# A change to a kernel

A Trainium2 kernel in raw Bass. Each change is traced through the code before it is run; then its result is given, and at the end why.

## The inputs

From the reference program:

~~~python
D_MODEL = 1024
BATCH = 1
SEQ = 512
DEPTH = 1
PLE_DIM = 256
HEAD_DIM = 64
D_CONF = 3 * D_MODEL // 8
D_SHORT = 3 * D_MODEL // 8
D_POOL = D_MODEL - D_CONF - D_SHORT
D_IN = 2 * D_CONF + 3 * D_SHORT + D_POOL
IN_SPLITS = tuple(int(v) for v in np.cumsum([D_CONF, D_CONF, D_SHORT, D_SHORT, D_SHORT]))
CONF_KERNEL = 31
SHORT_KERNEL = 3
POOL_WINDOWS = (2, 4, 8, 16)
N_POOL_GROUPS = len(POOL_WINDOWS)
POOL_GROUP = D_POOL // N_POOL_GROUPS
N_EXPERTS = 32
TOP_K = 4
D_EXPERT = D_MODEL
SWIGLU_LIMIT = 7.0
SWIGLU_ALPHA = 1.702
MOE_BLOCK = 128
LN_EPS = 1e-5
DEEPNORM_ALPHA = float((2 * DEPTH) ** 0.25)
DEEPNORM_BETA = float((8 * DEPTH) ** -0.25)
CTX_LEN = 256
GRID_W = 64
CHUNK = 64
EPS = 1e-6
A_HEADS = 8
A_DK = 128
A_DV = 128
A_CONV = 3
B_HEADS = 8
B_DK = 128
B_DV = 128
P_HEADS = 8
P_NKEYS = 128
P_EXPERTS = P_NKEYS * P_NKEYS
P_TOPK = 16
P_DQ = 128
P_BLOCK = 128
A_QKV = A_HEADS * (2 * A_DK + A_DV)
A_GATE = A_HEADS * A_DV
A_AB = 4 * A_HEADS
def setup_inputs(seed=0):
    out = dict(first_inputs(seed))
    for name, value in second_inputs(seed + 1).items():
        if name != "x":
            out[name + "_2"] = value
    return out
def setup_inputs(seed=0):
    import zlib
    import numpy as np
    out = dict(_drawn_inputs(seed))
    spreads = {}
    factors = {'conv_a_b': 3.426,
     'ln_a_b': 4.742,
     'router_b': 3.22,
     'b_gate_up': 8.0,
     'b_down': 6.585,
     'ln2_b': 2.712,
     'ctx_2': 6.857,
     'c_ctx_2': 8.0,
     'b_ada_2': 4.49,
     'norm1_w_2': 8.0,
     'a_log_2': 3.041,
     'gdn_norm_w_2': 8.0,
     'lb_logits_2': 8.0,
     'hg_norm_w_2': 8.0,
     'norm2_w_2': 8.0,
     'w_query_2': 8.0,
     'sub_keys_2': 8.0,
     'expert_u_2': 8.0,
     'expert_v_2': 8.0,
     'final_norm_w_2': 2.96}
    for name, (base, spread) in spreads.items():
        noise = np.random.default_rng([zlib.crc32(name.encode()), seed]).standard_normal(out[name].shape)
        drawn = base * np.exp(spread * noise) if base else spread * noise
        out[name] = __import__('jax').numpy.asarray(drawn.astype(out[name].dtype))
    for name, factor in factors.items():
        out[name] = (out[name] * factor).astype(out[name].dtype)
    return out
~~~

## The kernel

This version passes the check below. Parts that the changes do not touch are left out, as marked.

~~~python
from contextlib import ExitStack
import concourse.bass as bass
import numpy as np
from concourse import mybir
F32 = mybir.dt.float32
F32R = mybir.dt.float32r
U32 = mybir.dt.uint32
I32 = mybir.dt.int32
ACT = mybir.ActivationFunctionType
ALU = mybir.AluOpType
AX = mybir.AxisListType
P = 128
D = 1024
DC = D // P
# ... lines 15 to 22 left out
        self.eng, self.sem = eng, sem
        self.base, self.i, self.per, self.n = 0, 0, 0, 0
# ... lines 25 to 34 left out
        o.base, o.n = o.base + o.n, 0
# ... lines 36 to 49 left out
        o.base, o.i, o.per, o.n = o.base + n * o.per, 0, 0, 0
def need(eng, sem, value):
    if not isinstance(value, int) or value > 0:
        eng.wait_ge(sem, value)
# ... lines 54 to 60 left out
class Scope:
# ... lines 62 to 70 left out
    def sb(self, name, shape, dt=F32):
        return self.ctx.enter_context(self.nc.sbuf_tensor(f"{self.phase}_{name}", shape, dt))
    def ps(self, name, shape):
        return self.ctx.enter_context(self.nc.psum_tensor(f"{self.phase}_{name}", shape, F32))
    def sem(self, name):
        self.sems.append(self.nc.alloc_semaphore(f"{self.phase}_{name}"))
        return self.sems[-1]
    def block(self):
        return self.ctx.enter_context(self.nc.Block())
class Projection:
# ... lines 81 to 94 left out
    def loads(self, eng, after=None):
# ... lines 96 to 104 left out
    def multiply(self, pe):
        def body(i):
            for n in range(self.SLOTS):
                if self.split:
                    pe.wait_ge(self.low_made, i * self.SLOTS + n + 1)
                else:
                    pe.wait_ge(self.loaded[n], 16 * (i + 1))
                need(pe, self.taken, i * self.SLOTS + n - 1)
                for c in range(self.chunks):
                    for part, (out, x) in enumerate(zip(self.psum[n % 2], self.moving(c))):
                        flags = dict(start=c == 0, stop=c == self.chunks - 1)
                        if self.split:
                            last = split_matmul(pe, out, (self.high[:, n, c], self.low[:, n, c]), x, **flags)
                        else:
                            last = pe.matmul(out, self.slots[:, n, c], x, **flags)
                last.then_inc(self.products, 1)
        rounds(pe, self.tiles // self.SLOTS, body)
# ... lines 122 to 129 left out
    def take(self, eng, copy):
        def body(i):
            for n in range(self.SLOTS):
                eng.wait_ge(self.products, i * self.SLOTS + n + 1)
                copy(i, n, self.psum[n % 2]).then_inc(self.taken, 1)
        rounds(eng, self.tiles // self.SLOTS, body)
class Marks:
    def __init__(self, sem, names):
        self.sem, self.names, self.done, self.waited = sem, names, 0, {}
# ... lines 139 to 143 left out
    def after(self, eng, name, h):
        value = h * len(self.names) + self.names.index(name) + 1
        if h >= 0 and value > self.waited.get(eng.engine, 0):
            self.waited[eng.engine] = value
            eng.wait_ge(self.sem, value)
class Steps:
    def __init__(self, sem, names):
        self.sem, self.names, self.at = sem, names, 0
# ... lines 152 to 156 left out
    def after(self, eng, name, i):
        here = i is ROUND["now"] or isinstance(i, int) and i == ROUND["now"]
        count = self.names.index(name) + 1
        reach = count if here else count - len(self.names)
        if reach <= ROUND["waited"].get(id(self), -10 ** 6) or isinstance(i, int) and i < 0:
            return
        ROUND["waited"][id(self)] = reach
        eng.wait_ge(self.sem, i * len(self.names) + count)
# ... lines 165 to 171 left out
ADA_COLS, ADA_FIRST, ADA_ALL = 512, 4, 12
class Modulation:
    def __init__(self, s, w, blocks, bank, turn, silu_c, mod, b_ada, two, ready):
        self.w, self.blocks, self.bank, self.turn, self.ready = w, blocks, bank, turn, ready
        self.silu_c, self.mod, self.b_ada, self.two = silu_c, mod, b_ada, two
        self.slots = [s.sb(f"ada_w{n}", [P, DC, ADA_COLS]) for n in range(2)]
        self.rows = s.sb("ada_rows", [2, len(blocks), ADA_COLS])
        self.loaded = [s.sem(f"ada_w_loaded{n}") for n in range(2)]
        self.products, self.taken, self.turned, self.added = (s.sem(f"ada_{n}") for n in ("products", "taken", "turned", "added"))
    def load(self, sp, i):
        need(sp, self.products, i - 1)
        sp.dma_start(self.slots[i % 2][:], self.w[self.blocks[i]]).then_inc(self.loaded[i % 2], 16)
    def multiply(self, pe, i):
        pe.wait_ge(self.ready, 1)
        pe.wait_ge(self.loaded[i % 2], 16 * (i // 2 + 1))
        need(pe, self.taken, i)
        for c in range(DC):
            last = pe.matmul(self.bank[0:2, :], self.silu_c[:, c], self.slots[i % 2][:, c], start=c == 0, stop=c == DC - 1)
        last.then_inc(self.products, 1)
    def take(self, act, i):
        act.wait_ge(self.products, i + 1)
        act.activation(self.rows[:, i], self.bank[0:2, :], ACT.Copy).then_inc(self.taken, 1)
    def turn_all(self, pe):
        pe.wait_ge(self.taken, len(self.blocks))
        for i in range(len(self.blocks)):
            for j in range(ADA_COLS // P):
                n = i * ADA_COLS // P + j
                last = pe.transpose(self.turn[:, 2 * n:2 * n + 2], self.rows[:, i, j * P:(j + 1) * P], self.two[0:2, :])
        last.then_inc(self.turned, 1)
    def add(self, v):
        n = len(self.blocks) * ADA_COLS // P
        v.wait_ge(self.turned, 1)
        v.tensor_tensor(self.mod[:], self.turn[:, 0:2 * n].rearrange("p (n q) -> p n q", q=2),
                        self.b_ada[:].unsqueeze(2).to_broadcast([P, n, 2]), ALU.add).then_inc(self.added, 1)
def mixer_phase(nc, d):
    ORDER = (0, 3, 1, 4, 2, 5, 15, 16, 9, 12, 10, 13, 11, 14, 6, 7, 8)
    SLOTS = 4
    with Scope(nc, "mix") as s:
# ... lines 210 to 227 left out
        two, eps = s.sb("two", [P, 2]), s.sb("eps", [P, 1])
        cs = s.sb("cs", [P, 2, DC])
        silu_c = s.sb("silu_c", [P, DC, 2])
        mod = s.sb("mod", [P, ADA_FIRST * 4, 2])
        b_ada = s.sb("b_ada", [P, ADA_FIRST * 4])
# ... lines 233 to 235 left out
        bank = [s.ps(f"bank{n}", [P, SEQ]) for n in range(8)]
# ... lines 237 to 243 left out
        ada = Modulation(s, d["w_ada_2"], range(ADA_FIRST), bank[6], bank[7], silu_c, mod, b_ada, two, silu_made)
# ... lines 245 to 249 left out
        def _(v):
# ... lines 251 to 282 left out
            for g, w in enumerate(WINDOWS):
# ... lines 284 to 289 left out
                scaled = o.mark(v.tensor_scalar(sq[part, m], psums[part, m, dst, body], 1.0 / w, None, ALU.mult))
                tap(2, 17 + 4 * g)
                tap(2, 18 + 4 * g)
                v.wait_ge(dve, scaled)
# ... lines 294 to 337 left out
        def _(sp):
# ... lines 339 to 357 left out
            sp.wait_ge(ada.added, 1)
            sp.dma_start(d["mod"][:, 0:ADA_FIRST * 4], mod[:]).then_inc(mod_stored, 16)
# ... lines 360 to 362 left out
        def _(pool):
# ... lines 364 to 374 left out
            pool.memset(eps[:], LN_EPS).then_inc(zeroed, 1)
            pool.memset(two[:], 0.0).then_inc(zeroed, 1)
# ... lines 377 to 385 left out
            pool.affine_select(out=two[:], in_=two[:], compare_op=ALU.not_equal, fill=1.0, base=0,
                               pattern=[[-1, 2]], channel_multiplier=1).then_inc(zeroed, 1)
# ... lines 388 to 396 left out
        def _(pe):
# ... lines 398 to 423 left out
            def mean_of(c):
                pe.wait_ge(dve, at["added"] + c + 1)
                return pe.matmul(bank[2][:], ones_d[:], z[:, c], start=c == 0, stop=c == DC - 1)
            for n in range(DC):
                pe.wait_ge(out_loaded[n % SLOTS], 16 * (n // SLOTS + 1))
                if n > 1:
                    pe.wait_ge(dve, at["added"] + n - 1)
# ... lines 431 to 447 left out
        def _(act):
# ... lines 449 to 455 left out
            def root(bank, sem):
                act.activation(stat[:, 0], bank, ACT.Ln, bias=eps[:]).then_inc(sem, 1)
                act.wait_ge(sem, 1)
                act.activation(stat[:, 1], stat[:, 0], ACT.Exp, scale=-0.5).then_inc(sem, 1)
            for n in range(IN):
                evict(n)
                if n == 6:
                    act.wait_ge(loads, 16 * SMALL)
                    act.activation(silu_c[:], cs[:].rearrange("p q c -> p c q"), ACT.Silu).then_inc(silu_made, 1)
# ... lines 465 to 491 left out
def route_phase(nc, d):
    with Scope(nc, "route") as s:
# ... lines 494 to 503 left out
        before = s.sb("before", [P, P])
# ... lines 505 to 531 left out
        gbank = [s.ps(f"gate_bank{n}", [P, 512]) for n in range(2)]
        pbank = [s.ps(f"proj_bank{n}", [P, 512]) for n in range(2)]
# ... lines 534 to 617 left out
        def _(sp):
            sp.dma_start(hT[:], d["hT"].rearrange("(c p) t -> p c t", p=P)).then_inc(h_loaded, 16)
            sp.dma_start(rw[:], d["router_w"]).then_inc(r_loaded, 16)
            sp.dma_start(rb[:], d["router_b"].to_broadcast([P, EXPERTS])).then_inc(r_loaded, 16)
# ... lines 622 to 633 left out
        def _(pool):
# ... lines 635 to 637 left out
            pool.iota(lane[:], [[1, EXPERTS]], base=0, channel_multiplier=0,
                      allow_small_or_imprecise_dtypes=True).then_inc(built, 1)
            pool.iota(lo_base[:], [[P, EXPERTS]], base=0, channel_multiplier=0,
                      allow_small_or_imprecise_dtypes=True).then_inc(built, 1)
            pool.iota(blocks[:], [[1, SPILL]], base=0, channel_multiplier=0,
                      allow_small_or_imprecise_dtypes=True).then_inc(built, 1)
            pool.wait_ge(consts, 2)
            pool.affine_select(out=ident[:], in_=ident[:], compare_op=ALU.not_equal, fill=1.0, base=0,
                               pattern=[[-1, P]], channel_multiplier=1).then_inc(consts, 1)
            pool.affine_select(out=before[:], in_=before[:], compare_op=ALU.is_gt, fill=0.0, base=0,
                               pattern=[[1, P]], channel_multiplier=-1).then_inc(consts, 1)
# ... lines 649 to 707 left out
def expert_phase(nc, d):
    UNIT = 2 * D
    with Scope(nc, "moe") as s:
# ... lines 711 to 726 left out
        gu = [[s.ps(f"gate_bank{h}", [P, 512]), s.ps(f"up_bank{h}", [P, 512])] for h in range(HALVES)]
        down = [s.ps(f"down_bank{q}", [P, 512]) for q in range(2)]
        swap = [s.ps(f"swap_bank{q}", [P, 512]) for q in range(2)]
# ... lines 730 to 738 left out
        made, bias_cut = s.sem("consts_made"), s.sem("bias_cut")
# ... lines 740 to 804 left out
        def _(pool):
            pool.memset(ident[:], 0.0).then_inc(made, 1)
            pool.wait_ge(made, 1)
            pool.affine_select(out=ident[:], in_=ident[:], compare_op=ALU.not_equal, fill=1.0, base=0,
                               pattern=[[-1, P]], channel_multiplier=1).then_inc(made, 1)
# ... lines 810 to 905 left out
        def _(act):
# ... lines 907 to 922 left out
            def swished(i, h):
                act.wait_ge(gate_made, 2 * i + (h + 1))
                need(act, act_made, 2 * (i - 1) + (h + 1))
                act.activation(swish[:, h], gate[:, h], ACT.Silu, scale=SWISH).then_inc(swish_made, 1)
# ... lines 927 to 1070 left out
def combine_phase(nc, d):
    with Scope(nc, "combine") as s:
# ... lines 1073 to 1082 left out
        xT = s.sb("xT", [P, DC, SEQ + CTX])
        sq = s.sb("sq", [P, 2, SEQ + CTX])
# ... lines 1085 to 1094 stand in the diff
        sumx, sumc = s.ps("sum_tokens", [P, SEQ]), s.ps("sum_context", [P, CTX])
        small, rest_loaded, ctx_loaded, dest_loaded = (s.sem(n) for n in (
            "small_loaded", "rest_loaded", "context_loaded", "dest_loaded"))
# ... lines 1098 to 1106 stand in the diff
        @block.vector
        def _(v):
            o = Order(v, dve)
            v.wait_ge(small, 64)
            o.link(v.tensor_scalar(scale[:], mod[:, DC:2 * DC], 1.0, None, ALU.add))
# ... lines 1112 to 1133 left out
                                ALU.mult, ALU.add).then_inc(taken, 1)
            v.wait_ge(rooted, 4)
# ... lines 1136 to 1142 stand in the diff
            sp.dma_start(acc[:], d["rest"].rearrange("(t p) c -> p t c", p=P)).then_inc(rest_loaded, 16)
            sp.dma_start(gates[:], d["gates"]).then_inc(small, 16)
            sp.dma_start(ln2[:], d["ln2"]).then_inc(small, 16)
# ... lines 1146 to 1174 stand in the diff
            for t in range(TT):
                for k in range(TOP):
                    pool.indirect_dma_start(out=got[:, t, k], out_offset=None, in_=d["expert_rows"],
# ... lines 1178 to 1186 stand in the diff
                for t in range(TT):
                    last = pe.transpose(bank[c % 2][:, t * P:(t + 1) * P], acc[:, t, c * P:(c + 1) * P], ident[:])
                last.then_inc(swapped, 1)
            for c in range(DC):
# ... lines 1191 to 1210 stand in the diff
                act.activation(sq[:, c % 2], xT[:, c], ACT.Square).then_inc(squared, 1)
            act.wait_ge(swapped, 2 * DC)
            act.activation(root[:, 0:SEQ], sumx[:], ACT.Ln, scale=1.0 / D, bias=eps[:]).then_inc(rooted, 1)
            act.activation(root[:, SEQ:], sumc[:], ACT.Ln, scale=1.0 / D, bias=eps[:]).then_inc(rooted, 1)
            act.wait_ge(rooted, 3)
            act.activation(root[:], root[:], ACT.Exp, scale=-0.5).then_inc(rooted, 1)
            for c in range(DC):
# ... lines 1218 to 1225 stand in the diff
BOTH, ONLY = 5 * HEADS, 6 * HEADS
Z_K, Z_V, Z_FF, Z_FB, Z_I, Z_Q, Z_GA, Z_QB, Z_GB, Z_MA, Z_MB = (HEADS * n for n in range(11))
# ... lines 1228 to 1230 left out
def input_phase(nc, d):
    with Scope(nc, "zin") as s:
# ... lines 1233 to 1238 left out
        bank = [[s.ps(f"tokens{n}", [P, SEQ]), s.ps(f"context{n}", [P, CTX])] for n in range(2)]
        abank = s.ps("ab_bank", [P, TOK // P, AB])
# ... lines 1241 to 1243 left out
        both = Projection(s, "both", d["w_in_2"], 0, BOTH, lambda c: [(hi[:, c, part], lo[:, c, part]) for part in (slice(0, SEQ), slice(SEQ, TOK))],
                          [[b[0][:], b[1][:]] for b in bank], split=True)
        only = Projection(s, "only", d["w_in_2"], BOTH, ONLY, lambda c: [(hi[:, c, 0:SEQ], lo[:, c, 0:SEQ])], [[b[0][:]] for b in bank], split=True)
# ... lines 1247 to 1278 left out
        def _(pe):
# ... lines 1280 to 1286 left out
            both.multiply(pe)
            pe.wait_ge(both.taken, BOTH)
            only.multiply(pe)
# ... lines 1290 to 1309 left out
NB = TOK // P
# ... lines 1311 to 1323 left out
def delta_phase(nc, d):
# ... lines 1325 to 1328 left out
    with Scope(nc, "gdn") as s:
# ... lines 1330 to 1359 left out
        eps = s.sb("eps", [P, 1])
        t_bank, ut_bank = s.ps("t_bank", [P, 4, P]), s.ps("ut_bank", [P, 4, P])
        u_bank = [s.ps(f"u_bank{n}", [P, 4, P]) for n in range(2)]
        out, chain, pre_banks = s.ps("out", [P, SEQ]), s.ps("chain", [P, 4, P]), s.ps("pre_banks", [P, 8, P])
# ... lines 1364 to 1366 left out
        small, made, stored, pre_v, pre_a, pre_t, grow_stored = (s.sem(n) for n in (
            "small_loaded", "made", "stored", "setup_dve", "setup_act", "setup_pe", "grow_stored"))
# ... lines 1369 to 1394 left out
        b3 = lambda a, n=NB: a.unsqueeze(1).to_broadcast([P, n, P])
        c3 = lambda a, n=NB: a.unsqueeze(2).to_broadcast([P, n, P])
# ... lines 1397 to 1400 left out
        def level_mask(r, l, g):
            if g == 1:
                return lv[:, r:r + 2, l].unsqueeze(2).to_broadcast([P, 2, 2, P]).bitcast(U32)
            return lv[:, r + g // 2, l].unsqueeze(1).to_broadcast([P, 4, P]).bitcast(U32)
        head = lambda h: 0 <= h < HEADS
# ... lines 1406 to 1408 left out
        def _(sp):
            for dst, src in ((ab[:], d["ab"]), (alog[:], d["a_log_2"].to_broadcast([P, 2 * HEADS])),
                             (dtb[:], d["dt_bias_2"].to_broadcast([P, 2 * HEADS])), (cw[:], d["conv_w_2"]),
# ... lines 1412 to 1422 left out
            def load_grow(h):
                VP.after(sp, "dif_b", h - 1)
                AM.after(sp, "er_b", h - 1)
                for r in dirs:
                    sp.dma_start(grow[r][:].rearrange("p b t -> p (b t)"),
                                 d["grow"][h + r * HEADS:h + r * HEADS + 1, :].to_broadcast([P, TOK])).then_inc(loaded["grow"], 16)
# ... lines 1429 to 1450 left out
        def _(pool):
# ... lines 1452 to 1458 left out
            pool.affine_select(out=ident[:], in_=ident[:], compare_op=ALU.not_equal, fill=1.0, base=0,
                               pattern=[[-1, P]], channel_multiplier=1).then_inc(made, 1)
            for r, sign in enumerate((1, -1)):
                pool.affine_select(out=seen[r][:], in_=seen[r][:], compare_op=ALU.is_ge, fill=0.0, base=0,
                                   pattern=[[sign, P]], channel_multiplier=-sign).then_inc(made, 1)
                pool.affine_select(out=hide[r][:], in_=hide[r][:], compare_op=ALU.is_gt, fill=BIG, base=0,
                                   pattern=[[-sign, P]], channel_multiplier=sign).then_inc(made, 1)
                pool.affine_select(out=hidet[r][:], in_=hidet[r][:], compare_op=ALU.is_ge, fill=-BIG, base=0,
                                   pattern=[[sign, P]], channel_multiplier=-sign).then_inc(made, 1)
# ... lines 1468 to 1471 left out
            pool.memset(eps[:], RMS_EPS).then_inc(made, 1)
        @block.scalar
        def _(act):
# ... lines 1475 to 1488 left out
            def silu(h, n):
# ... lines 1490 to 1495 left out
                AP.mark(f"s{n}", h, act.activation(z[:], c[:], ACT.Silu))
# ... lines 1497 to 1500 left out
            def root_k(h):
                TP.after(act, "sumk", h)
                AP.mark("lnk", h, act.activation(rk[:], pre_flat[:, 0:WIDE], ACT.Ln, bias=eps[:]))
                AP.after(act, "lnk", h)
                AP.mark("rk", h, act.activation(rk[:], rk[:], ACT.Exp, scale=-0.5))
            def root_q(h):
                TP.after(act, "sumq", h)
                AP.mark("lnq", h, act.activation(rq[:], pre_flat[:, 0:SEQ], ACT.Ln, bias=eps[:]))
                AP.after(act, "lnq", h)
                AP.mark("rq", h, act.activation(rq[:], rq[:], ACT.Exp, scale=-0.5))
            def take(name, h, dst, n=NB):
                TP.after(act, {"ktok": "tk", "vtok": "tv", "mt_f": "tm_f", "mt_b": "tm_b"}.get(name, name), h)
                if name == "kk":
                    VP.after(act, "kkb_b", h - 1)
                elif name == "kq":
                    VM.after(act, "pt_b", h - 1)
                elif name == "vtok":
                    VM.after(act, "vb_b", h - 1)
                elif name == "ktok":
                    VM.after(act, "kd_b", h - 2)
                else:
                    TL.after(act, f"t{LAST}_2", h - 2)
                    VP.after(act, f"xta_{name[-1]}", h - 2)
                AP.mark(name, h, act.activation(dst, pre_banks[:, 0:n], ACT.Copy))
# ... lines 1525 to 1547 left out
            def gates(h):
                act.wait_ge(loaded["g"], 16 * (h + 1))
                VE.after(act, "o2", h - 1)
                AS.mark("gate", h, act.activation(gate[:], zg[:], ACT.Silu))
# ... lines 1552 to 1555 left out
            def root_out(h):
                TE.after(act, "sumsq", h)
                AE.mark("lno", h, act.activation(ro[:], pre_flat[:, 0:SEQ], ACT.Ln, bias=eps[:], scale=1.0 / P))
                AE.after(act, "lno", h)
                AE.mark("ro", h, act.activation(ro[:], ro[:], ACT.Exp, scale=-0.5))
            for p in PERIODS:
                n, lev, ahead = p + 1, head(p), head(p + 1)
                for l in LV:
# ... lines 1564 to 1574 left out
                    if l == 5 and ahead:
                        take("kq", n, kq[:], NBX)
# ... lines 1577 to 1585 left out
                    if l == 4 and ahead:
                        take("ktok", n, ktok[n % 2][:])
                    if l == 5 and ahead:
                        take("vtok", n, vtok[:])
                    if l == 6 and ahead:
                        take("mt_f", n, mt[n % 2][:, half(0)])
# ... lines 1592 to 1599 left out
                    if l == 4 and ahead:
                        take("kk", n, kk[:])
                        decay(n, 0)
                    if l == 6 and ahead:
                        take("mt_b", n, mt[n % 2][:, half(1)])
# ... lines 1605 to 1782 left out
        def _(ve):
            s_ = Order(ve, pre_v)
            ve.wait_ge(small, 96)
            s_.link(ve.tensor_tensor(sp1[:], ab[:, :, 0:2 * HEADS], dtb[:].unsqueeze(1).to_broadcast([P, NB, 2 * HEADS]), ALU.add))
# ... lines 1787 to 1791 left out
            s_.link(ve.tensor_tensor(sp1[:], sp1[:], alog[:].unsqueeze(1).to_broadcast([P, NB, 2 * HEADS]), ALU.mult))
# ... lines 1793 to 2004 left out
def scan_phase(nc, d):
# ... lines 2006 to 2012 left out
    with Scope(nc, "gla") as s:
# ... lines 2014 to 2028 left out
        lbl = s.sb("lb_logits", [P, 2, HEADS])
        lb, oml, lbm1 = (s.sb(n, [P, HEADS]) for n in ("lb", "oml", "lbm1"))
# ... lines 2031 to 2040 stand in the diff
        VG = Marks(s.sem("dve_gates"), ["k_f", "k_b"] + [f"{n}_{r}" for r in R for n in ("bc", "dm", "dl")])
        VS = Marks(s.sem("dve_scan"), [f"{n}_{r}" for r in R for n in ("kd", "ke", "qe")]
                   + [n for r in R for n in [f"pt_{r}", f"qd_{r}"] + steps(r)])
        VE = Marks(s.sem("dve_end"), ["o1", "o2"])
        AG = Marks(s.sem("act_gates"), ["sg_f", "sg_b", "q", "lf_f", "lf_b", "v0", "v1"])
# ... lines 2046 to 2055 left out
        head = lambda h: 0 <= h < HEADS
        PERIODS = range(-1, HEADS + 2)
        @block.sync
        def _(sp):
            sp.dma_start(lbl[:], d["lb_logits_2"]).then_inc(small, 16)
            sp.dma_start(nw[:], d["hg_norm_w_2"]).then_inc(small, 16)
            def load_f(h):
                for r in dirs:
                    AG.after(sp, f"sg_{R[r]}", h - 1)
                    sp.dma_start(fz[r][:], d["zT"][h + (Z_FF, Z_FB)[r]]).then_inc(loaded[f"f{r}"], 16)
            def load_qi(h):
                AG.after(sp, "q", h - 1)
                sp.dma_start(qz[:], d["zT"][h + Z_QB, :, 0:SEQ]).then_inc(loaded["q"], 16)
                TG.after(sp, "tv1", h - 1)
                sp.dma_start(iz[:], d["zT"][h + Z_I]).then_inc(loaded["i"], 16)
# ... lines 2071 to 2079 stand in the diff
                    sp.dma_start(d["obT"][p - 2], o2[:]).then_inc(stored, 16)
# ... lines 2081 to 2088 stand in the diff
            pool.memset(ident[:], 0.0).then_inc(made, 1)
            pool.memset(ones[:], 1.0 / P).then_inc(made, 1)
# ... lines 2091 to 2093 left out
            pool.memset(eps[:], RMS_EPS).then_inc(made, 1)
            pool.wait_ge(made, 6)
            pool.affine_select(out=ident[:], in_=ident[:], compare_op=ALU.not_equal, fill=1.0, base=0,
                               pattern=[[-1, P]], channel_multiplier=1).then_inc(made, 1)
            pool.memset(keep[:].rearrange("p (c n) -> p c n", n=CHUNK)[:, :, 0:1], 0.0).then_inc(made, 1)
            for r, sign in enumerate((1, -1)):
                pool.affine_select(out=mask[r][:], in_=mask[r][:], compare_op=ALU.is_ge, fill=0.0, base=0,
                                   pattern=[[sign, P]], channel_multiplier=-sign).then_inc(made, 1)
# ... lines 2102 to 2109 left out
            pool.wait_ge(gates_cleared, 16 * PEER_KEYS // 4)
        @block.scalar
# ... lines 2112 to 2117 stand in the diff
                    act.wait_ge(loaded[f"f{r}"], 16 * (h + 1))
                    VG.after(act, f"k_{R[r]}", h - 1)
                    AG.after(act, f"lf_{R[r]}", h - 1)
                    AG.mark(f"sg_{R[r]}", h, act.activation(sg[r][:], fz[r][:], ACT.Sigmoid))
                act.wait_ge(loaded["q"], 16 * (h + 1))
                VS.after(act, "qd_b", h - 2)
                AG.mark("q", h, act.activation(q[h % 2][:], qz[:], ACT.Silu))
            def values(h):
                TO.after(act, "out", h - 2)
                for n, (a, b) in enumerate(spans):
                    TG.after(act, f"tv{n}", h)
                    AG.mark(f"v{n}", h, act.activation(v[h % 2][:, a:b], tr[n][:, 0:b - a], ACT.Copy))
            def logs(h):
                act.wait_ge(lbs, 3)
                for r in dirs:
                    VG.after(act, f"bc_{R[r]}", h - 1)
                    AG.after(act, f"sg_{R[r]}", h)
                    AG.mark(f"lf_{R[r]}", h, act.activation(lf[r][:], sg[r][:], ACT.Ln, scale=oml[:, h:h + 1], bias=lb[:, h:h + 1]))
# ... lines 2136 to 2156 left out
            def keys(h, r):
                for n, (a, b) in enumerate(spans):
                    TS.after(act, f"tk{n}_{R[r]}", h)
                    TS.after(act, f"kv1_{R[r]}", h - 1)
                    AS.mark(f"kdt{n}_{R[r]}", h, act.activation(kdt[r][:, a:b], tr[n][:, 0:b - a], ACT.Copy))
# ... lines 2162 to 2167 left out
            def gates(h):
                act.wait_ge(loaded["g"], 16 * (h + 1))
                VE.after(act, "o2", h - 1)
                AN.mark("gate", h, act.activation(gate[:], gz[:], ACT.Silu))
            def log_out(h):
                TO.after(act, "sumsq", h)
                VE.after(act, "o1", h - 1)
                AN.mark("lno", h, act.activation(inv[:], ssb[:], ACT.Ln, scale=DK_SCALE ** 2, bias=eps[:]))
# ... lines 2176 to 2197 left out
        def _(pe):
            pe.wait_ge(made, 12)
            pe.wait_ge(lbs, 7)
            def turn_keys(h, r):
                VS.after(pe, f"kd_{R[r]}", h)
                for n, (a, b) in enumerate(spans):
                    if r:
                        AS.after(pe, f"kdt{n}_f", h)
                    else:
                        AG.after(pe, f"v{n}", h)
                    for c in range(a, b):
                        last = pe.transpose(tr[n][:, c - a], kd[r][:, c * P:(c + 1) * P], ident[:])
                    TS.mark(f"tk{n}_{R[r]}", h, last)
            def turn_values(h):
                pe.wait_ge(loaded["i"], 16 * (h + 1))
                for n, (a, b) in enumerate(spans):
                    AS.after(pe, f"kdt{n}_b", h - 1)
                    for c in range(a, b):
                        last = pe.transpose(tr[n][:, c - a], iz[:, c * P:(c + 1) * P], ident[:])
# ... lines 2217 to 2229 left out
            def updates(h, r):
                x = R[r]
                AS.after(pe, f"kdt1_{x}", h)
                AG.after(pe, "v1", h)
# ... lines 2234 to 2255 left out
                TO.mark("out", h, last)
            def sums(h):
# ... lines 2258 to 2263 stand in the diff
                    scores(p, 0)
                    updates(p, 0)
                    turn_keys(p, 1)
                    scores(p, 1)
                if head(p + 1):
# ... lines 2269 to 2275 stand in the diff
            ve.wait_ge(small, 32)
            ve.tensor_tensor(lb[:], lbl[:, 0], lbl[:, 1], ALU.subtract).then_inc(lbs, 1)
# ... lines 2278 to 2286 left out
            def lengths(h):
                for r in dirs:
                    AG.after(ve, f"sg_{R[r]}", h)
                    VS.after(ve, f"kd_{R[r]}", h - 1)
                    VG.mark(f"k_{R[r]}", h, ve.tensor_scalar(k[r][:], sg[r][:], lbm1[:, h:h + 1], oml[:, h:h + 1], ALU.mult, ALU.add))
            def sums_of_logs(h, r):
                x = R[r]
                order = (lambda a: a[:]) if r == 0 else (lambda a: a[:, ::-1])
                AG.after(ve, f"lf_{x}", h)
# ... lines 2296 to 2300 left out
                VG.mark(f"dm_{x}", h, ve.tensor_tensor(by_chunk(dm[r][:]), b[:, 0:NX],
                                                       b[:, 0:NX, mid[r]:mid[r] + 1].to_broadcast([P, NX, CHUNK]), ALU.subtract))
                VG.mark(f"dl_{x}", h, ve.tensor_tensor(by_chunk(dl[r][:]), b[:, :, end[r]:end[r] + 1].to_broadcast([P, NCH, CHUNK]),
                                                       b, ALU.subtract))
            def decayed(h, r):
# ... lines 2306 to 2314 left out
                AG.after(ve, "q", h)
                VS.mark(f"qe_{x}", h, ve.tensor_tensor(qe[r][:], q[h % 2][:], e1[r][:], ALU.mult))
            def visible(h, r):
# ... lines 2318 to 2320 left out
                VS.mark(f"pt_{x}", h, ve.copy_predicated(pt[r][:], mask[r][:].unsqueeze(1).to_broadcast([P, 4, P]).bitcast(U32), ptb[:]))
# ... lines 2322 to 2346 left out
            for p in PERIODS:
# ... lines 2348 to 2360 left out
                    sums_of_logs(p + 1, 0)
                if head(p):
# ... lines 2363 to 2368 stand in the diff
    with Scope(nc, "merge") as s:
        mh, ml = (s.sb(n, [P, DC, SEQ], F32R) for n in ("oa_high", "oa_low"))
# ... lines 2371 to 2373 left out
        part = s.sb("part", [P, 2, SEQ])
        sq = s.sb("sq", [P, 2, SEQ])
        root = s.sb("root", [P, SEQ])
        mod, w2, scale = s.sb("mod", [P, 6 * DC, 2]), s.sb("w2", [P, DC]), s.sb("scale", [P, DC])
        ones, ident, eps = s.sb("ones", [P, P]), s.sb("ident", [P, P]), s.sb("eps", [P, 1])
        oa, ob, t = x3, x2, mg[:, 0:DC]
        bank = [s.ps(f"bank{n}", [P, SEQ]) for n in range(4)]
        turn = [s.ps(f"turn{n}", [P, SEQ]) for n in range(2)]
        total = s.ps("total", [P, SEQ])
# ... lines 2383 to 2385 left out
        names = ("x2_loaded", "small_loaded", "made", "sigs", "w_high", "w_low", "products", "taken", "oa_high", "oa_low", "ob_high", "ob_low",
                 "merged", "merged_high", "merged_low", "scale_made", "squared", "summed", "rooted", "scaled", "t_made", "t_high", "t_low",
                 "turned", "tok_made", "stored")
        (x2_l, small, made, sigs, w_high, w_low, products, taken, oa_high, oa_low, ob_high, ob_low, merged, merged_high, merged_low,
         scale_made, squared, summed, rooted, scaled, t_made, t_high, t_low, turned, tok_made, stored) = (s.sem(n) for n in names)
        block = s.block()
        @block.vector
        def _(v):
# ... lines 2394 to 2404 left out
            v.tensor_scalar(scale[:], mod[:, SC2:SC2 + DC, 0], 1.0, None, ALU.add).then_inc(scale_made, 1)
# ... lines 2406 to 2425 left out
            for n in range(DC):
                k = 2 * DC + n
                v.wait_ge(products, k + 1)
                v.scalar_tensor_tensor(x3[:, n], bank[k % 4][:], mod[:, G1 + n, 0:1], x2[:, n], ALU.mult, ALU.add).then_inc(taken, 1)
# ... lines 2430 to 2434 left out
            for c in range(DC):
                v.scalar_tensor_tensor(t[:, c], x3[:, c], scale[:, c:c + 1], root[:], ALU.mult, ALU.mult).then_inc(scaled, 1)
# ... lines 2437 to 2443 left out
        def _(sp):
            def load(k):
                need(sp, w_low, k - SLOTS + 1)
                w = d[("w_pa_2", "w_pb_2", "w_o_2")[k // DC]][k % DC]
                sp.dma_start(raw[:, k % SLOTS], w.rearrange("p c e -> p (c e)")).then_inc(w_l[k % SLOTS], 16)
            load(0)
            for n in range(4):
                sp.dma_start(oa[:, 2 * n:2 * n + 2], d["oaT"][2 * n:2 * n + 2].rearrange("h p t -> p h t")).then_inc(oa_l[n], 16)
            load(1)
            sp.dma_start(mg[:, 0:DC], d["zT"][Z_MA:Z_MA + DC, :, 0:SEQ].rearrange("h p t -> p h t")).then_inc(mg_l[0], 16)
            load(2)
            load(3)
            sp.dma_start(mod[:], d["mod"]).then_inc(small, 16)
            sp.dma_start(w2[:], d["norm2_w_2"]).then_inc(small, 16)
            sp.dma_start(ob[:], d["obT"].rearrange("h p t -> p h t")).then_inc(ob_l, 16)
            load(4)
            sp.dma_start(mg[:, DC:2 * DC], d["zT"][Z_MB:Z_MB + DC, :, 0:SEQ].rearrange("h p t -> p h t")).then_inc(mg_l[1], 16)
            for k in range(5, 12):
                load(k)
            sp.wait_ge(ob_low, DC)
            sp.dma_start(x2[:], d["x2T"]).then_inc(x2_l, 16)
            for k in range(12, TILES):
                load(k)
# ... lines 2467 to 2470 left out
        def _(pool):
            pool.memset(ones[:], 1.0).then_inc(made, 1)
            pool.memset(eps[:], RMS_EPS).then_inc(made, 1)
            pool.memset(ident[:], 0.0).then_inc(made, 1)
            pool.wait_ge(made, 3)
            pool.affine_select(out=ident[:], in_=ident[:], compare_op=ALU.not_equal, fill=1.0, base=0,
                               pattern=[[-1, P]], channel_multiplier=1).then_inc(made, 1)
# ... lines 2478 to 2504 left out
        def _(act):
# ... lines 2506 to 2544 left out
            act.activation(root[:], total[:], ACT.Ln, scale=1.0 / D, bias=eps[:]).then_inc(rooted, 1)
            act.wait_ge(rooted, 1)
            act.activation(root[:], root[:], ACT.Exp, scale=-0.5).then_inc(rooted, 1)
            for c in range(DC):
                act.wait_ge(scaled, c + 1)
                act.activation(t[:, c], t[:, c], ACT.Identity, bias=mod[:, SH2 + c, 0:1]).then_inc(t_made, 1)
# ... lines 2551 to 2559 left out
def peer_phase(nc, d, th, tl, tok):
# ... lines 2561 to 2564 left out
    with Scope(nc, "peer") as s:
# ... lines 2566 to 2581 left out
        tick, eps = s.sb("tick", [P, 1]), s.sb("eps", [P, 1])
# ... lines 2583 to 2588 left out
        mod, wf = s.sb("mod", [P, 6 * DC, 2]), s.sb("wf", [P, DC])
# ... lines 2590 to 2604 left out
        bank = [s.ps(f"bank{n}", [P, SEQ]) for n in range(8)]
# ... lines 2606 to 2631 left out
        head = lambda h: slice(h * TOPK, (h + 1) * TOPK)
# ... lines 2633 to 2637 left out
        def _(v):
# ... lines 2639 to 2648 left out
            for h in range(HEADS):
# ... lines 2650 to 2669 left out
                for t in range(TT):
                    V.mark(f"cand{t}", h, v.tensor_tensor(cand[:, t].rearrange("p (a b) -> p a b", b=TOPK),
                                                          top[:, t, 0].unsqueeze(2).to_broadcast([P, TOPK, TOPK]),
                                                          top[:, t, 1].unsqueeze(1).to_broadcast([P, TOPK, TOPK]), ALU.add))
# ... lines 2674 to 2697 left out
                for c, key in enumerate((key1, key2)):
                    V.after(v, "topf", h)
                    wide = [P, TT * TOPK, TOPK]
                    V.mark(f"is{c}", h, v.tensor_tensor(is_at[:, c], posf[:, c].rearrange("p t k -> p (t k)").unsqueeze(2).to_broadcast(wide),
                                                        ramp[:].unsqueeze(1).to_broadcast(wide), ALU.is_equal))
                    V.after(v, f"is{c}", h)
                    four = is_at[:, c].rearrange("p (t k) a -> p t k a", t=TT)
                    V.mark(f"at{c}", h, v.tensor_tensor(four, four, topf[:, :, c].unsqueeze(2).to_broadcast([P, TT, TOPK, TOPK]), ALU.mult))
# ... lines 2706 to 2713 left out
                V.mark("cell", h, v.scalar_tensor_tensor(cell[:, :, head(h)], pair[:, 0:TD, head(h)], float(DENSE),
                                                         token[:, 0:TD].unsqueeze(2).to_broadcast([P, TD, TOPK]), ALU.mult, ALU.add))
                V.mark("expert", h, v.tensor_copy(expert[:, head(h)], pair[:, TD, head(h)]))
                V.mark("gates", h, v.tensor_tensor(gate[:, :, head(h)], eg[:], esum[:].unsqueeze(2).to_broadcast([P, TT, TOPK]), ALU.mult))
                low(h * PER + 12)
                if h:
# ... lines 2720 to 2722 left out
                    for t in range(TD):
                        D2.mark(f"same{t}", h - 1, v.tensor_tensor(same, pair[:, t, 0:h * TOPK].unsqueeze(1).to_broadcast(past),
                                                                   pair[:, t, head(h)].unsqueeze(2).to_broadcast(past), ALU.is_equal))
                        D2.after(v, f"same{t}", h - 1)
                        D2.mark(f"their{t}", h - 1, v.tensor_tensor(same, same, gate[:, t, 0:h * TOPK].unsqueeze(1).to_broadcast(past), ALU.mult))
# ... lines 2728 to 2798 left out
            for c in range(DC):
                o.mark(v.scalar_tensor_tensor(x3[:, c], bank[c][:], mod[:, G2 + c, 0:1], x3[:, c], ALU.mult, ALU.add))
# ... lines 2801 to 2805 left out
        def _(sp):
# ... lines 2807 to 2810 left out
            def load(k):
                need(sp, cut_low, k - 3)
                sp.dma_start(raw[:, k % 4], source(k)).then_inc(unit_l[k % 4], 16)
# ... lines 2814 to 2822 left out
            for k in range(LAST):
# ... lines 2824 to 2827 left out
                load(k)
# ... lines 2829 to 2834 left out
                if k == VBASE + 8:
                    V.after(sp, "gates", HEADS - 1)
                    sp.dma_start(x3, d["x3T"]).then_inc(x_l, 16)
                    sp.dma_start(mod[:], d["mod"]).then_inc(small, 16)
# ... lines 2839 to 2844 left out
        def _(pool):
            pool.memset(ident[:], 0.0).then_inc(made, 1)
            pool.iota(ramp[:], [[1, TOPK]], base=0, channel_multiplier=0, allow_small_or_imprecise_dtypes=True).then_inc(made, 1)
            pool.iota(token[:], [[P, TT]], base=0, channel_multiplier=1, allow_small_or_imprecise_dtypes=True).then_inc(made, 1)
            pool.memset(tick[:], 0.0).then_inc(made, 1)
            pool.memset(ones[:], 1.0).then_inc(made, 1)
            pool.memset(eps[:], RMS_EPS).then_inc(made, 1)
            pool.wait_ge(made, 6)
            pool.affine_select(out=ident[:], in_=ident[:], compare_op=ALU.not_equal, fill=1.0, base=0,
                               pattern=[[-1, P]], channel_multiplier=1).then_inc(made, 1)
            cells = d["gate_matrix"].rearrange("m e t -> (m e t)").unsqueeze(1)
# ... lines 2856 to 2925 left out
        def _(act):
# ... lines 2927 to 2930 left out
            def take(k):
                act.wait_ge(products, k + 1)
                if is_query(k):
                    T.after(act, "scores", k // PER - 1)
                    act.activation(qs[:, k % PER], bank[k % 4][:], ACT.Copy).then_inc(taken, 1)
                else:
                    m = u_tile(k)
                    need(act, hid_stored[m % 2], 16 * (m // 2))
                    act.activation(gel[:, m % 2], bank[k % 4][:, 0:DENSE], ACT.Gelu).then_inc(taken, 1)
# ... lines 2940 to 2981 left out
            act.activation(root, bank[0][:], ACT.Ln, scale=1.0 / D, bias=eps[:]).then_inc(rooted, 1)
# ... lines 2983 to 3056 left out
~~~

## The check

Each version is built for the chip and then run in the instruction-level simulator with its race detector on. The run must end, and the outputs must be finite and agree with the reference within bounds. A version can fail by a data race, a semaphore race, a deadlock, NaN or inf, wrong values, a read of memory that it has not written, or a refusal by the build. The simulator fills memory that was never written with NaN and refuses most reads of bytes that still belong to an earlier tile.

## Change 1, to the kernel above

~~~diff
--- before.py
+++ after.py
@@ -1085,10 +1085,7 @@
         hT = s.sb("hT", [P, DC, SEQ + CTX])
         root = s.sb("root", [P, SEQ + CTX])
         mod = s.sb("mod", [P, 2 * DC, 2])
-        late = s.sb("late_mod", [P, 4 * DC, 2])
-        b_ada = s.sb("b_ada", [P, 4 * DC])
-        cs, silu_c = s.sb("cs", [P, 2, DC]), s.sb("silu_c", [P, DC, 2])
-        two, eps = s.sb("two", [P, 2]), s.sb("eps", [P, 1])
+        eps = s.sb("eps", [P, 1])
         w1 = s.sb("w1", [P, DC])
         scale = s.sb("scale", [P, DC, 2])
         bank = [s.ps(f"bank{n}", [P, 512]) for n in range(2)]
@@ -1098,9 +1095,7 @@
         gathered = [s.sem(f"rows_gathered{t}") for t in range(TT)]
         made, dve, rooted, swapped, taken, squared, stored = (s.sem(n) for n in (
             "made", "dve_steps", "rooted", "swapped", "taken", "squared", "stored"))
-        late_loaded, silu_made, scaled, shifted, late_stored = (s.sem(n) for n in ("late_loaded", "silu_made", "scaled", "shifted", "late_stored"))
-        ada = Modulation(s, d["w_ada_2"], range(ADA_FIRST, ADA_ALL), s.ps("ada_bank", [P, ADA_COLS]), s.ps("ada_turn", [P, 8 * DC]),
-                         silu_c, late, b_ada, two, silu_made)
+        scaled, shifted = s.sem("scaled"), s.sem("shifted")
         block = s.block()
         at = {}
         parts = ((slice(0, SEQ), 0), (slice(SEQ, SEQ + CTX), 1))
@@ -1136,7 +1131,6 @@
             for c in range(DC):
                 for part, q in parts:
                     v.scalar_tensor_tensor(hT[:, c, part], xT[:, c, part], scale[:, c, q:q + 1], root[:, part], ALU.mult, ALU.mult).then_inc(scaled, 1)
-            ada.add(v)
         @block.sync
         def _(sp):
             sp.dma_start(dest[:], d["dest"]).then_inc(dest_loaded, 16)
@@ -1146,29 +1140,18 @@
             sp.dma_start(mod[:], d["mod"][:, 0:2 * DC]).then_inc(small, 16)
             sp.dma_start(w1[:], d["norm1_w_2"]).then_inc(small, 16)
             sp.dma_start(xT[:, :, SEQ:], d["ctxT"].rearrange("(c p) t -> p c t", p=P)).then_inc(ctx_loaded, 16)
-            sp.dma_start(cs[:, 0], d["c_2"]).then_inc(late_loaded, 16)
-            sp.dma_start(cs[:, 1], d["c_ctx_2"]).then_inc(late_loaded, 16)
-            sp.dma_start(b_ada[:], d["b_ada_2"][:, 2 * DC:]).then_inc(late_loaded, 16)
-            for i in range(ADA_ALL - ADA_FIRST):
-                ada.load(sp, i)
             sp.wait_ge(taken, DC)
             sp.dma_start(d["x2T"], xT[:, :, 0:SEQ]).then_inc(stored, 16)
             for c in range(DC):
                 sp.wait_ge(shifted, 2 * c + 2)
                 sp.dma_start(d["h2T"][:, c], hT[:, c]).then_inc(stored, 16)
-            sp.wait_ge(ada.added, 1)
-            sp.dma_start(d["mod"][:, 2 * DC:], late[:]).then_inc(late_stored, 16)
-            sp.wait_ge(late_stored, 16)
             sp.wait_ge(stored, 16 * (DC + 1))
         @block.gpsimd
         def _(pool):
             pool.memset(ident[:], 0.0).then_inc(made, 1)
             pool.memset(ones[:], 1.0).then_inc(made, 1)
-            pool.memset(two[:], 0.0).then_inc(made, 1)
             pool.memset(eps[:], RMS_EPS).then_inc(made, 1)
-            pool.wait_ge(made, 4)
-            pool.affine_select(out=two[:], in_=two[:], compare_op=ALU.not_equal, fill=1.0, base=0,
-                               pattern=[[-1, 2]], channel_multiplier=1).then_inc(made, 1)
+            pool.wait_ge(made, 3)
             pool.affine_select(out=ident[:], in_=ident[:], compare_op=ALU.not_equal, fill=1.0, base=0,
                                pattern=[[-1, P]], channel_multiplier=1).then_inc(made, 1)
             pool.wait_ge(dest_loaded, 16)
@@ -1178,9 +1161,7 @@
                                             in_offset=bass.IndirectOffsetOnAxis(ap=dest[:, t, k:k + 1], axis=0)).then_inc(gathered[t], 16)
         @block.tensor
         def _(pe):
-            for i in range(5):
-                ada.multiply(pe, i)
-            pe.wait_ge(made, 6)
+            pe.wait_ge(made, 4)
             pe.wait_ge(dve, at["normed"])
             for c in range(DC):
                 need(pe, taken, c - 1)
@@ -1191,20 +1172,12 @@
                 pe.wait_ge(squared, c + 1)
                 pe.matmul(sumx[:], ones[:], sq[:, c % 2, 0:SEQ], start=c == 0, stop=c == DC - 1)
                 pe.matmul(sumc[:], ones[:], sq[:, c % 2, SEQ:], start=c == 0, stop=c == DC - 1).then_inc(swapped, 1)
-            for i in range(5, ADA_ALL - ADA_FIRST):
-                ada.multiply(pe, i)
-            ada.turn_all(pe)
         @block.scalar
         def _(act):
-            act.wait_ge(late_loaded, 48)
-            act.activation(silu_c[:], cs[:].rearrange("p q c -> p c q"), ACT.Silu).then_inc(silu_made, 1)
-            for i in range(4):
-                ada.take(act, i)
             act.wait_ge(dve, at["var"])
             act.activation(rstd[:], rstd[:], ACT.Sqrt).then_inc(rooted, 1)
-            ada.take(act, 4)
             act.wait_ge(ctx_loaded, 16)
-            act.wait_ge(made, 6)
+            act.wait_ge(made, 4)
             for c in range(DC):
                 act.wait_ge(taken, c + 1)
                 need(act, swapped, DC + c - 1 if c > 1 else 0)
@@ -1218,8 +1191,6 @@
                 for part, q in parts:
                     act.wait_ge(scaled, 2 * c + q + 1)
                     act.activation(hT[:, c, part], hT[:, c, part], ACT.Identity, bias=mod[:, c, q:q + 1]).then_inc(shifted, 1)
-                if c % 3 == 1:
-                    ada.take(act, 5 + c // 3)
 HEADS = 8
 GRID_W = 64
 TOK = SEQ + CTX
@@ -2031,10 +2002,18 @@
         nw, eps = s.sb("nw", [P, 1]), s.sb("eps", [P, 1])
         ident, ones = s.sb("ident", [P, P]), s.sb("ones", [P, P])
         zeros = s.sb("zeros", [P, 4, DENSE])
+        cs, silu_c = s.sb("cs", [P, 2, DC]), s.sb("silu_c", [P, DC, 2])
+        late, b_ada = s.sb("late_mod", [P, 4 * DC, 2]), s.sb("b_ada", [P, 4 * DC])
+        w_ada = [s.sb(f"w_ada{n}", [P, DC, ADA_COLS]) for n in range(2)]
+        w_ada_loaded = [s.sem(f"w_ada_loaded{n}") for n in range(2)]
+        late_loaded, silu_made, ada_products, late_made, late_stored = (s.sem(n) for n in (
+            "late_loaded", "silu_made", "ada_products", "late_made", "late_stored"))
         gates_cleared = s.sem("gates_cleared")
         tr = [s.ps(f"transposes{n}", [P, 4, P]) for n in range(2)]
         kvb = [s.ps(f"kv{n}", [P, 4, P]) for n in range(3)]
         ptb, ob, ssb = s.ps("scores", [P, 4, P]), s.ps("out", [P, SEQ]), s.ps("sumsq", [P, SEQ])
+        ada_sums = tr[1][:, 2:4].rearrange("p a t -> p (a t)")[:, 0:8 * DC].rearrange("p (n q) -> p n q", q=2)
+        LATE = ADA_ALL - ADA_FIRST
         loaded = {n: s.sem(f"{n}_loaded") for n in ("f0", "f1", "i", "q", "g")}
         small, made, stored, lbs = s.sem("small_loaded"), s.sem("made"), s.sem("stored"), s.sem("bounds")
         steps = lambda x: [f"s{c}_{x}" for c in range(NCH - 1)]
@@ -2071,9 +2050,16 @@
             def load_gate(h):
                 AN.after(sp, "gate", h - 1)
                 sp.dma_start(gz[:], d["zT"][h + Z_GB, :, 0:SEQ]).then_inc(loaded["g"], 16)
+            def load_ada(i):
+                need(sp, ada_products, i - 1)
+                sp.dma_start(w_ada[i % 2][:], d["w_ada_2"][ADA_FIRST + i]).then_inc(w_ada_loaded[i % 2], 16)
             load_f(0)
             load_qi(0)
             load_gate(0)
+            sp.dma_start(cs[:, 0], d["c_2"]).then_inc(late_loaded, 16)
+            sp.dma_start(cs[:, 1], d["c_ctx_2"]).then_inc(late_loaded, 16)
+            sp.dma_start(b_ada[:], d["b_ada_2"][:, 2 * DC:]).then_inc(late_loaded, 16)
+            load_ada(0)
             for p in PERIODS:
                 if head(p - 2):
                     VE.after(sp, "o2", p - 2)
@@ -2081,8 +2067,13 @@
                 if head(p + 2):
                     load_f(p + 2)
                     load_qi(p + 2)
+                if 0 < p + 1 < LATE:
+                    load_ada(p + 1)
                 if head(p) and p:
                     load_gate(p)
+            sp.wait_ge(late_made, 1)
+            sp.dma_start(d["mod"][:, 2 * DC:], late[:]).then_inc(late_stored, 16)
+            sp.wait_ge(late_stored, 16)
             sp.wait_ge(stored, 16 * HEADS)
         @block.gpsimd
         def _(pool):
@@ -2112,6 +2103,8 @@
         def _(act):
             act.wait_ge(lbs, 1)
             act.activation(lb[:], lb[:], ACT.Sigmoid).then_inc(lbs, 1)
+            act.wait_ge(late_loaded, 48)
+            act.activation(silu_c[:], cs[:].rearrange("p q c -> p c q"), ACT.Silu).then_inc(silu_made, 1)
             act.wait_ge(made, 12)
             def sigmoids(h):
                 for r in dirs:
@@ -2258,6 +2251,15 @@
                 AO.after(pe, "sq", h)
                 AN.after(pe, "lno", h - 1)
                 TO.mark("sumsq", h, pe.matmul(ssb[:], ones[:], sq[:], start=True, stop=True))
+            def modulate(i, part):
+                pe.wait_ge(silu_made, 1)
+                pe.wait_ge(w_ada_loaded[i % 2], 16 * (i // 2 + 1))
+                for j in (2 * part, 2 * part + 1):
+                    for c in range(DC):
+                        last = pe.matmul(ada_sums[:, i * ADA_COLS // P + j], w_ada[i % 2][:, c, j * P:(j + 1) * P], silu_c[:, c],
+                                         start=c == 0, stop=c == DC - 1)
+                if part:
+                    last.then_inc(ada_products, 1)
             for p in PERIODS:
                 if head(p):
                     turn_keys(p, 0)
@@ -2269,7 +2271,9 @@
                     turn_values(p + 1)
                 if head(p):
                     updates(p, 1)
+                    modulate(p, 0)
                     outputs(p)
+                    modulate(p, 1)
                     sums(p)
         @block.vector
         def _(ve):
@@ -2363,6 +2367,9 @@
                     states(p, 1)
                 if head(p + 1):
                     sums_of_logs(p + 1, 1)
+            ve.wait_ge(late_loaded, 48)
+            ve.wait_ge(ada_products, LATE)
+            ve.tensor_tensor(late[:], ada_sums, b_ada[:].unsqueeze(2).to_broadcast([P, 4 * DC, 2]), ALU.add).then_inc(late_made, 1)
 G1, SH2, SC2, G2 = 2 * DC, 3 * DC, 4 * DC, 5 * DC
 def merge_phase(nc, d, th, tl, tok):
     TILES, SLOTS = 3 * DC, 4
~~~

### Trace

**Step 1. The diff in order.**
- `combine_phase` buffers: `late`, `b_ada`, `cs`, `silu_c`, `two` and the `Modulation` with its two PSUM banks go; `eps`, `scaled`, `shifted` stay.
- `combine_phase` engines: `ada.add`, the loads, the store of `d["mod"][:, 2*DC:]`, the `two` memset and select, the multiplies and the takes go. `made` thresholds move from 4 and 6 to 3 and 4.
- `scan_phase` buffers: `cs`, `silu_c`, `late`, `b_ada`, two `w_ada` slots and six semaphores arrive. `ada_sums` is a view of `tr[1][:, 2:4]`. `LATE` is 8.
- `scan_phase` sync: `load_ada`, three small loads, and the store of `late` at the end.
- `scan_phase` scalar: Silu into `silu_c`.
- `scan_phase` tensor: `modulate(p, 0)` after `updates(p, 1)`, `modulate(p, 1)` after `outputs(p)`.
- `scan_phase` vector: one add from `ada_sums` into `late`.

**Step 2. Counts in combine.** `made` gets three memsets (ident, ones, eps). The pool waits for 3 and the ident select brings 4. PE and ACT wait for 4, so both see all four. The vector's `small` wait of 64 covers gates, ln2, mod and w1, which all remain. The removed waits on `late_loaded`, `ada.taken` and `ada.turned` guarded only removed buffers. `stored` still ends at 16*(8+1), matching one `x2T` store and eight `h2T` stores.

**Step 3. DRAM `mod`.** Columns 0:16 come from the mix phase, and combine reads only those. Columns 16:48 now come from scan, whose sync engine waits for `late_stored` 16 before its block ends. The printed readers of the full `mod` are in merge and peer, which follow scan. No printed line between reads columns 16 and up.

**Step 4. Weight slots.** `load_ada(0)` runs ahead of the loop. At p=0, i=1 needs `ada_products` ≥ 0, so there is no wait. At p=1, i=2 goes to slot 0 and waits for 1, which `modulate(0, 1)` gives after its last read of slot 0. At p=6, i=7 waits for 6, given by `modulate(5, 1)`. At p=-1, `0 < 0` is false. PE waits for 16*(i//2+1): i=0 gives 16, i=2 gives 32, i=7 gives 64. Each slot has its own semaphore and at most one load in flight, so a partial count cannot satisfy a wait.

**Step 5. Could sync now block for ever?** At period p it waits for `modulate(p-1, 1)` before `load_gate(p)`. That multiply needs weight p-1, loaded at sync period p-2 (or earlier), and `outputs(p-1)`. The iz and qz data for head p, which `turn_values(p)` needs in PE period p-1, were loaded in sync period p-2. The gate for head p-1 was loaded in period p-1, before this wait. No printed line closes a cycle. ACT's wait for `late_loaded` 48 needs three loads that follow only loads with no waits.

**Step 6. Operands.** The stationary operand `w_ada[i % 2][:, c, j*P:(j+1)*P]` is [128,128], the moving operand `silu_c[:, c]` is [128,2], and the output is [128,2] in PSUM, all fp32. Column i*4+j runs from 0 to 31 and matches the old `turn_all` order of n. The view `[:, 0:64]` of 256 columns gives [P,32,2], equal to `late`. The final add has one PSUM input. The new weight slots take 2*8*512*4 = 32 KiB per partition; the total cannot be formed from the printed lines.

**Step 7. Written bits in the shared bank.** `tr[1]` is exactly one 2 KiB bank. Do the `start` flags destroy something? The Trainium skill's PSUM page says that a first matmul clears bits over the whole bank and leaves data. Each j group is eight consecutive matmuls on one in-order engine, with no transpose between, so no open group loses its bits. Earlier finished columns keep their data. Transposes into `tr[1][:, c-a]` use c from the second span; with six token blocks and a four-block first bank it holds two, at indices 0 and 1, clear of columns 256 and up. The spans definition itself is left out.

**Step 8. Who else uses that bank while `modulate` writes?** PE order for p=0 is: `turn_keys(0,0)`, scores, updates, `turn_keys(0,1)`, scores, then `turn_values(1)`, `updates(0,1)`, `modulate(0,0)`, `outputs(0)`, `modulate(0,1)`, `sums(0)`.
`turn_values(1)` transposes into `tr[1]`. ACT then runs `AG.mark(f"v{n}", h, act.activation(v[h % 2][:, a:b], tr[n][:, 0:b - a], ACT.Copy))` with h=1, n=1, a read of the `tr[1]` bank.
Which PE wait covers that read before `modulate(0,0)`? `updates(0,1)` waits for `kdt1_b` of head 0 and for `AG.after(pe, "v1", h)` with h=0. Both are older than `v1` of head 1. `modulate` waits only for `silu_made` and `w_ada_loaded`. The first PE wait for `v1` of head 1 is in `turn_keys(1, 0)`, in the next period.

**Step 9. Could an indirect wait order it?** `updates(0,1)` may also wait on DVE state steps in unseen lines. DVE depends on ACT's `lf_f` of head 1, but `AG` names list `lf_f` and `lf_b` before `v0` and `v1`, so that mark says nothing about `v1`. No printed line makes DVE or PE wait for an ACT step after `v1` of head 1 before `modulate(0,0)`. The unseen parts of `updates` and of ACT's period loop limit certainty. In time, the updates may take longer than the two ACT copies, but a delay is not an order.

**Step 10. Is it a conflict although the columns differ?** ACT reads columns 0 to 255, PE writes columns 256 and up, same bank, all four quadrants. The PSUM page says that two engines on one bank and quadrant at once collide even at disjoint columns. The pair repeats for p=0 to 6. At p=7 there is no `turn_values(8)`, so it is absent.

**Step 11. The last reader.** DVE waits for `ada_products` 8, given after `modulate(7, 1)`. PE afterwards writes only `ssb`, and ACT's `kdt1_b` of head 7 was awaited by `updates(7,1)`. This read is ordered.

**Step 12. Weighing.** Values, counts and slots hold. The fault left is the unordered pair on the `tr[1]` bank: ACT's `v1` copy of head p+1 against `modulate(p, 0)`, first met at p=0. It would be reported as a PSUM bank race if bank conflicts are judged by order. A pass remains possible if an unseen wait orders the pair, or if only overlap in time or in bytes counts. The forecast is a data race.

Verdict before the run: it fails with a data race (chance of passing: 40 in 100).

### Result

The version failed with a data race.

~~~text
PsumBankConflict: PSUM bank conflict (core 0): PE WRITE(gla_transposes1) and the earlier Activation READ(gla_transposes1) both use PSUM bank 1, partitions 0-31, and nothing orders them: the earlier instruction is Activation instruction #1296 and engine PE is only synchronized with Activation instructions through #1289.
Prior Instruction I-11395 : ACT Activation wait:S[gla_pe_gates]>=4 out=[dt.float32@gla_v1_set+512:[[768, 128], [1, 256]]] in=[dt.float32@gla_transposes1_set:[[512, 128], [1, 256]], 0, 1, 0] func=ActivationFunctionType.Copy  update:S[gla_act_gates]++1
Current Instruction I-11865 :  PE Matmult wait:S[gla_w_ada_loaded0]>=16 out=[dt.float32@gla_transposes1_set+256:[[512, 128], [1, 2]]] in=[dt.float32@gla_silu_c_set:[[16, 128], [1, 2]], dt.float32@gla_w_ada0_set:[[4096, 128], [1, 128]]] start_tensor_calc=True stop_tensor_calc=False tile_size=(128, 128) tile_position=(0, 0) 
~~~

## Trying a fix

Step 8 found this pair. Activation #1296, waiting on `gla_pe_gates` 4, is head 1's `v1` copy; the PE Matmult waiting on `gla_w_ada_loaded0` 16 opens `modulate(0, 0)`, with PE synchronized only through #1289. PE needs that mark before the first multiply.

~~~diff
--- before.py
+++ after.py
@@ -2272,4 +2272,6 @@
                 if head(p):
                     updates(p, 1)
+                    if head(p + 1):
+                        AG.after(pe, "v1", p + 1)
                     modulate(p, 0)
                     outputs(p)
~~~

The wait orders the `v1` read before both halves of `modulate`; the next `tr[1]` read needs later transposes. The guard excludes head 8. The new risk is deadlock, if ACT needed `outputs(p)` before `v1` of head p+1. The run logged that read before `modulate(0, 0)`, which argues against it; later periods likely keep the order. No count or space changes. A conflict or wrong value hidden so far remains possible. Chance of passing: 88 in 100.

The patched version passed the check.

The passing run bears out the missing order; the patched version was not run on a chip. The patch cures the fault: PE now holds `modulate(p, 0)` and what follows it in its order until the `v1` copy of head p+1 is done. The change stays whole. The forecast's "later periods likely keep the order" guessed at left-out ACT lines. The run ended, so no deadlock arose.

## Why change 1 failed

The deciding rule is that two engines on one bank and quadrant must be ordered even at disjoint columns. The check applies it, and the Trainium skill's PSUM page states it. Before the change, the next PE write to `tr[1]` after `turn_values(p + 1)` was in `turn_keys(p + 1, 0)`, behind its own `v1` wait.

A chip would be harmed if the two overlap: the PSUM page gives error 1004 and mostly wrong read data. Whether they overlap in time on a chip was not measured.

The trace in hindsight. Steps 8 and 10 decided it, and both hold.

Step 1 is false in "six semaphores arrive": two `w_ada_loaded` plus `late_loaded`, `silu_made`, `ada_products`, `late_made` and `late_stored` make seven. Step 5 is false in naming `qz` among the data that `turn_values(p)` needs: its printed lines wait for `loaded["i"]` and read only `iz`.

Step 9 rested on left-out lines of `updates` and of ACT's loop; the failing run settles that nothing there orders the pair at p=0. The second-bank span, left out in step 7, is settled by the 256 columns read. The doubt in step 12, whether order or overlap counts, is settled by "nothing orders them".

The patched version passed, so the slots, counts and values of steps 2 to 7 hid no second fault that the check reports.

To carry over. When a new access is put on unused columns of a PSUM bank, check that it is ordered, directly or through other waits, against every read or write that another engine makes in that bank and quadrant, whichever of the two comes first. Here that included the copy for the next head.
